# A change to a kernel

A Trainium2 kernel in raw Bass. Each change is traced through the code before it is run; then its result is given, and at the end why.

## The inputs

From the reference program:

~~~python
D_MODEL = 2048
BATCH = 1
SEQ = 256
DEPTH = 1
N_MIXERS = 3
D_FF = 4 * D_MODEL
D_PLE = 256
NORM_EPS = 1e-6
LN_EPS = 1e-5
NEG = -1e30
NSA_HEADS = 16
NSA_KV_HEADS = 4
NSA_HPG = NSA_HEADS // NSA_KV_HEADS
NSA_HEAD_DIM = D_MODEL // NSA_HEADS
NSA_CMP_LEN = 32
NSA_CMP_STRIDE = 16
NSA_CMP_HIDDEN = NSA_HEAD_DIM
NSA_SEL_LEN = 64
NSA_SEL_TOPK = 16
NSA_SEL_LOCAL = 2
NSA_WINDOW = 512
NSA_Q_BLOCK = 32
NSA_FORCE = 1e9
NSA_IN_WIDTH = NSA_HEADS * NSA_HEAD_DIM + 6 * NSA_KV_HEADS * NSA_HEAD_DIM + 3 * NSA_HEADS
CONV_WIDTH = 31
CONV_INNER = D_MODEL
GLA_HEADS = 4
GLA_DK = D_MODEL // 2 // GLA_HEADS
GLA_DV = D_MODEL // GLA_HEADS
GLA_GATE_RANK = 16
GLA_GATE_NORM = 16.0
GLA_CHUNK = 64
GLA_IN_WIDTH = 2 * GLA_HEADS * GLA_DK + 2 * GLA_HEADS * GLA_DV + GLA_GATE_RANK
MIX_WIDTH = D_MODEL
BLOCK = 128
EPS = 1e-6
SWA_HEADS = 16
SWA_KV_HEADS = 2
SWA_HEAD_DIM = 64
SWA_GROUP = SWA_HEADS // SWA_KV_HEADS
WINDOW = 128
REL_BUCKETS = 32
REL_MAX_DIST = 128
MLA_HEADS = 8
def setup_inputs(seed=0):
    out = dict(first_inputs(seed))
    for name, value in second_inputs(seed + 1).items():
        if name != "x":
            out[name + "_2"] = value
    return out
def setup_inputs(seed=0):
    import zlib
    import numpy as np
    out = dict(_drawn_inputs(seed))
    spreads = {}
    factors = {'norm_mix': 8.0,
     'norm_ffn': 3.435,
     'norm_ple': 200.0,
     'norm_final': 2.675,
     'nsa_cmp_pos_k': 8.0,
     'nsa_cmp_pos_v': 8.0,
     'b_mod_2': 3.643,
     'attn_norm_g_2': 8.0,
     'swa_sinks_2': 26.67,
     'rel_bias_2': 3.228,
     'mla_q_norm_g_2': 8.0,
     'mla_kv_norm_g_2': 8.0,
     'mlp_norm_g_2': 6.149,
     'final_norm_g_2': 21.9}
    for name, (base, spread) in spreads.items():
        noise = np.random.default_rng([zlib.crc32(name.encode()), seed]).standard_normal(out[name].shape)
        drawn = base * np.exp(spread * noise) if base else spread * noise
        out[name] = __import__('jax').numpy.asarray(drawn.astype(out[name].dtype))
    for name, factor in factors.items():
        out[name] = (out[name] * factor).astype(out[name].dtype)
    return out
~~~

## The kernel

This version passes the check below. Parts that the changes do not touch are left out, as marked.

~~~python
from contextlib import ExitStack, contextmanager
import concourse.bass as bass
from concourse import mybir
import numpy as np
F32 = mybir.dt.float32
F32R = mybir.dt.float32r
BF16 = mybir.dt.bfloat16
ALU = mybir.AluOpType
ACT = mybir.ActivationFunctionType
AX = mybir.AxisListType
P = 128
S = 256
D = 2048
T = S // P
KC = D // P
BANKS = KC // 2
NW = 512
NG = D // NW
# ... lines 19 to 22 left out
NSA_HEADS, NSA_G, DH = 16, 4, 128
HPG = NSA_HEADS // NSA_G
CMP_LEN, CMP_STRIDE = 32, 16
N_CMP = (S - CMP_LEN) // CMP_STRIDE + 1
CPAD = 32
SWA_HEADS, SWA_KV, SWA_D, WINDOW, BUCKETS = 16, 2, 64, 128, 32
MLA_HEADS, Q_RANK, KV_RANK, NOPE, ROPE, VD = 8, 384, 128, 128, 64, 128
QK = NOPE + ROPE
GT = 3 * P
# ... lines 32 to 35 left out
PARTS = 4
ROWS = P // PARTS
# ... lines 38 to 40 left out
    def at(self, sem, ahead=0):
        v = self.n.get(sem, 0) + ahead
        return self.reg * self.per[sem] + v if self.reg is not None and self.per.get(sem) else v
    def next(self, sem, k=1):
        self.n[sem] = self.n.get(sem, 0) + k
        return self.at(sem)
@contextmanager
def loop(engine, counts, trips, per):
    before = dict(counts.n)
# ... lines 50 to 57 left out
def program(nc, a):
    with ExitStack() as ctx:
# ... lines 60 to 88 left out
        G = area(16384)
        U = area(43008)
# ... lines 91 to 98 left out
        vcmp = place("vcmp", [P, NSA_HEADS, DH], at=G)
        cprob = place("cprob", [P, T, NSA_HEADS, CPAD], at=G + 8192)
        cprobT = place("cprobT", [P, NSA_G, S], at=G + 12288)
# ... lines 102 to 105 left out
        vtok = place("vtok", [P, 2, T, NW], at=U + 32768)
        xn = place("xn", [P, T, D], at=U)
# ... lines 108 to 130 left out
        ident = place("ident", [P, P])
# ... lines 132 to 144 left out
        norm = place("norm", [P, 3, 4])
        affine = place("affine", [P, KC])
# ... lines 147 to 151 left out
        COL = dict(mix=0, ffn=16, ple=32, attn=48, mlp=64, q=80, kv=83, b=P, k=P + 96, v=2 * P, c=2 * P + CMP_LEN)
# ... lines 153 to 155 left out
        tmp = place("tmp", [P, 2, S], at=work)
        ps = ctx.enter_context(nc.psum_tensor("ps", [P, 8, 512], F32))
        modrow = place("modrow", [6 * KC, P], at=work + 4096)
        rows_scratch = nc.dram_tensor("modulation_rows", [6 * KC, P], F32).ap()
        scratch = nc.dram_tensor("bias_by_distance", [SWA_HEADS, 2, GT], F32R).ap()
        def sem(name):
            return ctx.enter_context(nc.semaphore(name))
        landed = [sem(f"landed{i}") for i in range(SLOTS)]
        upper_ready, lower_ready, step_used = sem("upper_ready"), sem("lower_ready"), sem("step_used")
        direct_used = sem("direct_used")
        half_copied, evacuated = sem("half_copied"), sem("evacuated")
# ... lines 167 to 173 left out
        rows_turned, cols_ready, c_sigmoid, c_ready = sem("rows_turned"), sem("cols_ready"), sem("c_sigmoid"), sem("c_ready")
        bias_placed, bias_sum, bias_table, bias_stored = sem("bias_placed"), sem("bias_sum"), sem("bias_table"), sem("bias_stored")
        h_ready, squares, squares_v, mean_ready = sem("h_ready"), sem("squares"), sem("squares_v"), sem("mean_ready")
# ... lines 177 to 182 stand in the diff
        scaled_a, scaled_v, turned, x_upper, x_ready = sem("scaled_a"), sem("scaled_v"), sem("turned"), sem("x_upper"), sem("x_ready")
        mod_cols = sem("mod_cols")
        gain_landed, p_landed, p_turned, p_upper, p_ready = sem("gain_landed"), sem("p_landed"), sem("p_turned"), sem("p_upper"), sem("p_ready")
# ... lines 186 to 189 left out
        cmp_out, cmp_stored = sem("cmp_out"), sem("cmp_stored")
# ... lines 191 to 194 left out
        c_scores, c_shifted, c_exp, c_scaled, c_turned, c_prob = sem("c_scores"), sem("c_shifted"), sem("c_exp"), sem("c_scaled"), sem("c_turned"), sem("c_prob")
        scores, bias_ready, exps, prob_ready = sem("scores"), sem("bias_ready"), sem("exps"), sem("prob_ready")
# ... lines 197 to 202 stand in the diff
        v_stored = sem("v_stored")
        pads_ready, krope_ready, kv_done = sem("pads_ready"), sem("krope_ready"), sem("kv_done")
# ... lines 205 to 225 left out
            return [(0, 2, 0, n), (2, 2, 0, n)]
        def gate_view(t, g, branch):
# ... lines 228 to 233 stand in the diff
            return (1 + j // 2, j % 2) if kind == "nsa" else (1 + j % 2, j // 2)
        def late_scores(sb, kind):
# ... lines 236 to 241 left out
        def _(sp):
# ... lines 243 to 249 left out
            def unit(src, K, N, frees=(lower_ready, 2)):
# ... lines 251 to 255 left out
                sp.dma_start(dst, src).then_inc(landed[slot], 16)
            def mod_unit(row, col):
# ... lines 258 to 261 left out
                src = w_mod[row, col].rearrange("(m b) (q n) -> b q m n", b=ROWS, q=PARTS)
                for m in range(PARTS):
                    sp.dma_start(modraw[:, slot, m * NW:(m + 1) * NW], src[:, :, m, :]).then_inc(mod_landed[slot], 16)
# ... lines 265 to 362 left out
        def _(pool):
            c = Counts()
            def link(op):
                op.then_inc(pool_step, 1)
                pool.wait_ge(pool_step, c.next(pool_step))
# ... lines 368 to 414 left out
            for i in range(4):
                for part in range(2):
                    src = bass.AP(scratch.tensor, (8 * i + part) * GT, [[1, P], [2 * GT, 4], [1, 2 * P]])
                    pool.dma_start(toes[:, part, i], src).then_inc(toe_landed[i], 16)
            pool.wait_ge(pv_done, len(NSA_JOBS) + 4)
            for m, gain in ((2, gain1), (5, gain2)):
                src = bass.AP(rows_scratch.tensor, m * D, [[0, P], [1, D]])
# ... lines 422 to 425 left out
        def _(act):
            c = Counts()
            st = dict(unit=0, step=0)
            def link(op):
                op.then_inc(act_step, 1)
                act.wait_ge(act_step, c.next(act_step))
            def split(K, N, spec, first):
# ... lines 433 to 443 left out
                src = slot_view(raw, slot, K, N)[:, k0:k0 + nk, n0:n0 + nn]
# ... lines 445 to 456 left out
            def group_summed(ahead):
                act.wait_ge(step_used, c.at("steps", -ahead))
            def none(ahead):
                c.next("groups")
            def copy_half(parity):
                def f(ahead):
                    group_summed(ahead)
                    act.wait_ge(evacuated, c.at("groups"))
                    nc.scalar.activation(half[:], ps[:, 4 * parity:4 * parity + 4, S:2 * S],
                                         ACT.Copy).then_inc(half_copied, 1)
                    c.next("groups")
                return f
            def first_half(ahead):
                group_summed(ahead)
                nc.scalar.activation(half[:], ps[:, 0:4, S:2 * S], ACT.Copy).then_inc(half_copied, 1)
                c.next("groups")
            def upper_hidden(g):
                def f(ahead):
                    act.wait_ge(squared, c.next(squared))
                    nc.scalar.activation(hidden[:, 4 * g:4 * g + 4, 0, :], summed[:],
                                         ACT.Copy).then_inc(hidden_upper, 1)
# ... lines 478 to 483 left out
            def squares_ahead(load_roots=True):
                if load_roots:
                    link(nc.scalar.activation(norm[:, 1, 2:3], eps[:, 0:1], ACT.Sqrt))
                if st_groups():
                    act.wait_ge(evacuated, c.at("groups"))
                for i, (o, n) in enumerate(PIECES[:-1]):
                    square(0, i, o, n, act_step)
            def root():
                act.wait_ge(mean_ready, c.next(mean_ready))
                nc.scalar.activation(norm[:, 1, 0:2], norm[:, 0, 0:2], ACT.Sqrt, bias=eps[:, 0:1],
                                     scale=1.0 / D).then_inc(rms_ready, 1)
# ... lines 495 to 499 left out
            def root_of(t):
                act.wait_ge(mean_ready, c.next(mean_ready))
                nc.scalar.activation(norm[:, 1, t:t + 1], norm[:, 0, t:t + 1], ACT.Sqrt, bias=eps[:, 0:1],
                                     scale=1.0 / D).then_inc(rms_ready, 1)
                c.next(rstd_ready)
            def square_sum(g):
                def f(ahead):
                    act.wait_ge(evacuated, c.at("groups"))
                    square(0, g, g * NW, NW, h_squared)
                return f
            def square_gained(g):
                def f(ahead):
                    act.wait_ge(gained, g + 1)
                    square(0, g, g * NW, NW, act_step, sumsq2)
                    if g == NG - 2:
                        square(1, g, g * NW, NW, act_step, sumsq2)
                return f
            def roots_of_both():
                act.wait_ge(mean_ready, c.next(mean_ready))
                nc.scalar.activation(norm[:, 1, 0:2], norm[:, 0, 0:2], ACT.Sqrt, bias=eps[:, 1:2], scale=1.0 / D)
                nc.scalar.activation(norm[:, 1, 2:4], norm[:, 0, 2:4], ACT.Sqrt, bias=eps[:, 0:1],
                                     scale=1.0 / D).then_inc(rms_ready, 1)
                c.next(rstd_ready)
            def rescale(norms):
                for t in range(T):
                    if t:
                        act.wait_ge(scaled_v, 4 * norms)
                    nc.scalar.activation(h[:, t, :], h[:, t, :], ACT.Copy,
                                         scale=norm[:, 2, 2 + t:3 + t]).then_inc(h_rescaled, 1)
            def to_features(gain, shift=None, ahead=SLOTS, behind_scales=None, behind=None):
                if not behind:
                    act.wait_ge(rstd_ready, c.at(rstd_ready))
                b0 = 4 * ((st_groups() + 1) % 2)
                def scale(q):
                    nc.scalar.activation(xn[:, 0, q * NW:(q + 1) * NW], h[:, 0, q * NW:(q + 1) * NW], ACT.Copy,
                                         scale=norm[:, 2, 0:1]).then_inc(scaled_a, 1)
                if not behind:
                    scale(0)
                    scale(1)
                if behind_scales:
                    behind_scales()
                for b in range(BANKS):
                    if b in (1, 3) and not behind:
                        scale((b + 3) // 2)
# ... lines 544 to 551 stand in the diff
                            op = nc.scalar.activation(xs[:, k, 0, :], src, ACT.Identity, scale=gain[:, k:k + 1],
                                                      bias=shift[:, k:k + 1])
                    op.then_inc(x_upper, 1)
# ... lines 555 to 560 left out
            def all_evacuated():
                act.wait_ge(evacuated, c.at("groups"))
# ... lines 563 to 565 left out
            link(nc.scalar.activation(norm[:, 1, 2:3], eps[:, 0:1], ACT.Sigmoid))
# ... lines 567 to 569 left out
            def tile_squares(t, half_):
                def f():
                    if t == 0:
                        if half_ == 0:
                            act.wait_ge(x_first, 16)
                        for i in range(2):
                            act.wait_ge(x_landed[2 * half_ + i], 16)
                    o = half_ * 2 * NW
                    nc.scalar.activation(summed[:].rearrange("p a s -> p (a s)"), h[:, t, o:o + 2 * NW], ACT.Square,
                                         accum_out=sumsq[:, t, half_:half_ + 1]).then_inc(in_squares, 1)
                    act.wait_ge(in_squares, c.next(in_squares))
# ... lines 581 to 596 left out
                def f(ahead):
                    act.wait_ge(hidden_folded, i + 1)
                    nc.scalar.activation(csig[:], ps[:, 2, P:P + NSA_G * N_CMP], ACT.Sigmoid).then_inc(cmp_sigmoid, 1)
                return f
            def hidden_copy(i):
                def f(ahead):
                    act.wait_ge(layer_used, 2 * i + 2)
                    nc.scalar.activation(hsum[:], ps[:, 2, 0:P], ACT.Copy).then_inc(hidden_copied, 1)
                return f
            def gates_half(ahead):
                group_summed(ahead)
                nc.scalar.activation(gsum[:, 0, :], ps[0:48, 4, S:2 * S], ACT.Copy).then_inc(gate_half, 1)
# ... lines 609 to 615 left out
            def scores_out(ahead):
                act.wait_ge(bias_stored, 16)
                act.wait_ge(c_rows, 1)
                nc.scalar.activation(crows[:].rearrange("p u n -> p (u n)"), ps[:, 6:8, :].rearrange("p b n -> p (b n)"),
                                     ACT.Copy).then_inc(c_copied, 1)
            def pause(ahead):
                pass
            group([hidden_copy(0), gates_half, hidden_sigmoid(0), gates_sigmoid, pause, scores_out])
            hidden_copy(1)(0)
            hidden_sigmoid(1)(0)
# ... lines 626 to 637 stand in the diff
                    act.wait_ge(bias_ready, c.next(bias_ready))
                    for j in range(HPG):
                        if kind == "swa" and j == 1:
# ... lines 641 to 645 left out
                        b, half_ = late_place(kind, j)
                        src = ps[:, sb, P * j:P * j + P] if t == 0 else ps[:, sb + b, S * half_:S * half_ + S]
                        o = P * HPG * t + w * j
                        col = HPG * t + j
                        op = nc.scalar.activation(prob[:, n % 2, o:o + w], src, ACT.Exp,
                                                  bias=stat[:, 1, n % 2, col:col + 1], scale=scale,
                                                  accum_out=stat[:, 2, n % 2, col:col + 1])
                    op.then_inc(exps, 1)
            def job_turned(n, kind):
# ... lines 655 to 658 left out
                nc.scalar.activation(probT[:, n % 2, :], ps[:, tb:tb + 3, :].rearrange("p b n -> p (b n)"),
                                     ACT.Copy).then_inc(probT_ready, 1)
# ... lines 661 to 667 left out
            def attention(jobs, base, scale_of, after_first=None, ahead_of_last=0):
                for n in range(len(jobs) + 2):
# ... lines 670 to 680 left out
                    if n >= 2:
                        part = mix_parts(jobs, n - 2, base)
                        if part:
                            k, m, src = part
                            act.wait_ge(pv_done, base + n - 1)
                            nc.scalar.activation(xs[:, k:k + m, 0, :], src, ACT.Copy).then_inc(mix_upper, 1)
# ... lines 687 to 690 left out
            def pin_upper(ahead):
                act.wait_ge(p_turned, 1)
                nc.scalar.activation(pin[:, :, 0, :], ps[:, 2, :].rearrange("p (k s) -> p k s", s=S),
                                     ACT.Copy).then_inc(p_upper, 1)
# ... lines 695 to 697 left out
            def upper_pair(b, bank):
                act.wait_ge(turned, c.next(turned))
                for k in (2 * b, 2 * b + 1):
                    op = nc.scalar.activation(xs[:, k, 0, :], ps[:, bank, S * (k % 2):S * (k % 2) + S], ACT.Copy,
                                              scale=vcol[:, COL["ffn"] + k:COL["ffn"] + k + 1])
                op.then_inc(x_upper, 1)
            def tile_squares(t, half_):
                o = half_ * 2 * NW
                nc.scalar.activation(summed[:].rearrange("p a s -> p (a s)"), h[:, t, o:o + 2 * NW], ACT.Square,
                                     accum_out=sumsq[:, t, half_:half_ + 1]).then_inc(row_squares, 1)
                act.wait_ge(row_squares, c.next(row_squares))
            def raw_features():
                for s in range(8):
                    split(4, NW, std_steps(NW)[s % 2], s % 2 == 0)
                    if s == 2:
                        none(0)
                        bank = 4 * (st_groups() % 2) + 2
# ... lines 715 to 762 left out
                def f(ahead):
                    group_summed(ahead)
                    act.wait_ge(evacuated, c.at("groups"))
                    b = 4 * (c.n["groups"] % 2)
                    nc.scalar.activation(half[:].rearrange("p (t a) s -> p t (a s)", t=T), ps[:, b:b + 2, :],
                                         ACT.Sigmoid).then_inc(ple_gate, 1)
                    c.next("groups")
# ... lines 770 to 802 left out
            def latent_roots(ahead):
                act.wait_ge(lat_squares, 1)
                nc.scalar.activation(norm[:, 1, 0:2], norm[:, 0, 0:2], ACT.Sqrt, bias=eps[:, 0:1], scale=1.0 / Q_RANK)
                nc.scalar.activation(norm[:, 1, 2:4], norm[:, 0, 2:4], ACT.Sqrt, bias=eps[:, 0:1],
                                     scale=1.0 / KV_RANK).then_inc(lat_rms, 1)
            def latent_upper(ahead):
                for k in range(4):
                    act.wait_ge(lat_turned, k // 2 + 1)
                    dst = cqs[:, k, 0, :] if k < 3 else ckvs[:, 0, 0, :]
                    op = nc.scalar.activation(dst, ps[:, 2 + k // 2, S * (k % 2):S * (k % 2) + S], ACT.Copy,
                                              scale=vcol[:, COL["q"] + k:COL["q"] + k + 1])
# ... lines 814 to 880 left out
        def _(dve):
            c = Counts()
            st = dict(unit=0, step=0, mod=0)
            def link(op):
                op.then_inc(dve_step, 1)
                dve.wait_ge(dve_step, c.next(dve_step))
            def split(K, N, spec, first):
# ... lines 888 to 891 left out
                src = slot_view(raw, slot, K, N)[:, k0:k0 + nk, n0:n0 + nn]
# ... lines 893 to 933 left out
            def group_summed(ahead):
                dve.wait_ge(step_used, c.at("steps", -ahead))
            def done(op):
                op.then_inc(evacuated, 1)
                c.next("groups")
            def own_before():
                if c.n.get("groups", 0):
                    dve.wait_ge(evacuated, c.at("groups"))
            def columns_out(parity, dst):
                def f(ahead):
                    dve.wait_ge(half_copied, c.next(half_copied))
                    done(nc.vector.tensor_tensor(dst, ps[:, 4 * parity:4 * parity + 4, 0:S], half[:], ALU.add))
                return f
            def square(parity):
                def f(ahead):
                    dve.wait_ge(half_copied, c.next(half_copied))
                    done(nc.vector.tensor_tensor(summed[:], ps[:, 4 * parity:4 * parity + 4, 0:S], half[:], ALU.add))
                    own_before()
                    nc.vector.scalar_tensor_tensor(summed[:], summed[:], 0.0, summed[:], ALU.max,
                                                   ALU.mult).then_inc(squared, 1)
                return f
            def lower_hidden(g):
                def f(ahead):
                    dve.wait_ge(hidden_upper, c.next(hidden_upper))
                    nc.vector.tensor_tensor(hidden[:, 4 * g:4 * g + 4, 1, :], summed[:],
                                            hidden[:, 4 * g:4 * g + 4, 0, :], ALU.subtract).then_inc(hidden_ready, 1)
# ... lines 960 to 963 left out
                def f(ahead):
                    group_summed(ahead)
                    hv = h[:, :, g * NW:(g + 1) * NW]
                    own_before()
                    if row_scale is not None:
                        for t in range(T):
                            op = nc.vector.scalar_tensor_tensor(hv[:, t], ps[:, 4 * parity + t, :], row_scale[:, t:t + 1], hv[:, t],
                                                                ALU.mult, ALU.add)
                        done(op)
                        return
                    if gain is None:
                        done(nc.vector.tensor_tensor(hv, rows_of(parity), hv, ALU.add))
                        return
                    gv = gain[:, g * NW:(g + 1) * NW].unsqueeze(1).to_broadcast([P, T, NW])
                    sv = half[:].rearrange("p (t a) s -> p t (a s)", t=T)
                    link(nc.vector.tensor_tensor(sv, rows_of(parity), gv, ALU.mult))
                    done(nc.vector.tensor_tensor(hv, sv, hv, ALU.add))
                return f
            def copy_rows(parity, dst):
                def f(ahead):
                    group_summed(ahead)
                    done(nc.vector.tensor_copy(dst, rows_of(parity)[:, :, 0:dst.shape[-1]]))
                return f
            def square_piece(i, junk, sem_):
                o, n = PIECES[i]
                v = h[:, 1, o:o + n]
                nc.vector.tensor_tensor_reduce(junk[:, 0:n], v, v, 1.0, 0.0, ALU.mult, ALU.add,
# ... lines 991 to 997 left out
            def mean(pieces):
                dve.wait_ge(squares, c.next(squares))
                nc.vector.tensor_reduce(norm[:, 0, 0:2], sumsq[:, :, 0:pieces], AX.X, ALU.add).then_inc(mean_ready, 1)
                dve.wait_ge(rms_ready, c.next(rms_ready))
                nc.vector.reciprocal(norm[:, 2, 0:2], norm[:, 1, 0:2]).then_inc(rstd_ready, 1)
# ... lines 1003 to 1007 left out
            def scale_tile(shift=None, gain=None):
                for q in range(4):
                    nc.vector.tensor_scalar(xn[:, 1, q * NW:(q + 1) * NW], h[:, 1, q * NW:(q + 1) * NW],
                                            norm[:, 2, 1:2], None, ALU.mult).then_inc(scaled_v, 1)
                if shift is not None:
                    nc.vector.scalar_tensor_tensor(affine[:], shift[1], 1.0, gain, ALU.add, ALU.mult).then_inc(mod_cols, 1)
# ... lines 1014 to 1031 stand in the diff
                    if shift is not None:
                        dve.wait_ge(x_ready, c.at(x_ready, b + 1))
                    if b >= ahead:
# ... lines 1035 to 1037 left out
                    if mods is not None and b in mods:
                        add_mod(mods[b])
                c.next(x_ready, BANKS)
            def mean_of(t):
                nc.vector.tensor_reduce(norm[:, 0, t:t + 1], sumsq[:, t, 0:len(PIECES)], AX.X, ALU.add).then_inc(mean_ready, 1)
                dve.wait_ge(rms_ready, c.next(rms_ready))
                nc.vector.reciprocal(norm[:, 2, t:t + 1], norm[:, 1, t:t + 1]).then_inc(rstd_ready, 1)
                dve.wait_ge(rstd_ready, c.next(rstd_ready))
            def final_norm(gain, bank):
# ... lines 1047 to 1052 left out
                for t in range(T):
# ... lines 1054 to 1059 left out
                    nc.vector.tensor_tensor(hv, sv, hv, ALU.add).then_inc(tile_added, 1)
# ... lines 1061 to 1067 left out
                    nc.vector.tensor_scalar(h[:, t, o1:o], h[:, t, o1:o], norm[:, 2, t:t + 1], None, ALU.mult).then_inc(out_v, 1)
# ... lines 1069 to 1081 left out
            def input_factor(ahead):
                dve.wait_ge(in_squares, 2 * T)
                nc.vector.tensor_reduce(norm[:, 0, 0:2], sumsq[:, :, 0:2], AX.X, ALU.add).then_inc(mean_ready, 1)
# ... lines 1085 to 1102 left out
            def bias_table_out():
                dve.wait_ge(bias_flipped, 1)
                dve.wait_ge(bias_placed, 1)
                src = ps[0:SWA_HEADS, 4, P:2 * P]
                nc.vector.tensor_copy(table[:, 1, P:2 * P], src).then_inc(bias_upper, 1)
# ... lines 1108 to 1110 left out
                def f(ahead):
                    dst = heads[:, bass.ds(i * 4, 4), :]
                    columns_out(parity, dst)(ahead)
                    factored(i)
# ... lines 1115 to 1122 left out
            def values_out(dst):
                def f(ahead):
                    group_summed(ahead)
                    for t in range(T):
                        op = nc.vector.tensor_scalar(dst[:, t], ps[:, t, :], norm[:, 2, t:t + 1], None, ALU.mult)
                    done(op)
                return f
# ... lines 1130 to 1136 left out
                def f(ahead):
                    own_before()
                    link(nc.vector.memset(what, 0.0))
# ... lines 1140 to 1143 left out
            def blocks(i, half_):
                def f(ahead):
                    src = heads[:, 16 + 4 * i:20 + 4 * i, :].rearrange("p g (m b) -> p g m b", b=CMP_STRIDE)
                    dst = blk[:, CMP_STRIDE * half_:CMP_STRIDE * (half_ + 1), 0:NSA_G * N_CMP].rearrange("p l (g n) -> p g n l", n=N_CMP)
                    o = COL["kv"[i]] + CMP_STRIDE * half_
                    for g in range(NSA_G):
                        op = nc.vector.tensor_tensor(dst[:, g], src[:, g, half_:half_ + N_CMP],
                                                     vcol[:, o:o + CMP_STRIDE].unsqueeze(1).to_broadcast([P, N_CMP, CMP_STRIDE]),
                                                     ALU.add)
                    if half_:
                        op.then_inc(blk_ready, 1)
                return f
            def hidden_silu(i):
                def f(ahead):
                    dve.wait_ge(cmp_sigmoid, i + 1)
                    nc.vector.tensor_tensor(hid[:, :, 3 * CPAD:3 * CPAD + N_CMP],
                                            ps[:, 2, P:P + NSA_G * N_CMP].rearrange("p (g n) -> p g n", n=N_CMP),
                                            csig[:], ALU.mult).then_inc(hid_ready, 1)
                return f
            def keys_out(ahead):
                dve.wait_ge(direct_used, 1)
                nc.vector.tensor_copy(kcmp[:].rearrange("p g n -> p (g n)"), ps[:, 3, 0:P]).then_inc(cmp_stored, 1)
# ... lines 1166 to 1170 left out
            values_out(vtok[:, 0])(1)
            def gates_sum(ahead):
                dve.wait_ge(gate_half, 1)
                done(nc.vector.tensor_tensor(gsum[:, 1, :], ps[0:48, 4, 0:S], gsum[:, 0, :], ALU.add))
# ... lines 1175 to 1180 left out
            for t in range(T):
                for j in range(HPG):
                    src = ps[:, 6 + t, P * j:P * j + P].rearrange("p (g n) -> p g n", n=CPAD)[:, :, 0:N_CMP]
                    dst = cprob[:, t].rearrange("p (g j) n -> p g j n", g=NSA_G)[:, :, j, 0:N_CMP]
                    op = nc.vector.scalar_tensor_tensor(
                        dst, src, DH ** -0.5, cmask[:, 0, t].unsqueeze(1).to_broadcast([P, NSA_G, N_CMP]), ALU.mult, ALU.add)
            link(op)
            link(nc.vector.tensor_reduce(cstat[:, 0, :], flat, AX.X, ALU.max))
# ... lines 1189 to 1195 stand in the diff
                link(nc.vector.reciprocal(cstat[:, 2, :], cstat[:, 1, :]))
                dve.wait_ge(gate_ready, 1)
                dve.wait_ge(bias_stored, 16)
# ... lines 1199 to 1201 left out
                for t in range(T):
                    op = nc.vector.tensor_tensor(cprob[:, t, :, 0:N_CMP], cprob[:, t, :, 0:N_CMP],
                                                 cmask[:, 1, t].unsqueeze(1).to_broadcast([P, NSA_HEADS, N_CMP]), ALU.mult)
# ... lines 1205 to 1221 stand in the diff
                    return
                dve.wait_ge(mix_upper, c.next(mix_upper))
                if kind == "swa":
                    k, w, src = 2 * i, 2, ps[:, 6 + i % 2, :].rearrange("p (c s) -> p c s", s=S)
                else:
                    k, w = (4 * i if kind == "nsa" else 8 + 4 * i), 4
                    src = ps[:, 6:8, :].rearrange("p b (c s) -> p (b c) s", s=S)
                nc.vector.tensor_tensor(xs[:, k:k + w, 1, :], src, xs[:, k:k + w, 0, :],
                                        ALU.subtract).then_inc(mix_ready, 1)
            SCORE_SCALE = {"nsa": DH ** -0.5, "swa": 1.0, "mla": QK ** -0.5}
            def maxima(job, m, t):
# ... lines 1233 to 1235 left out
                src = ps[:, sb, :].rearrange("p (h k) -> p h k", k=P) if t == 0 else late_scores(sb, kind)
                top = stat[:, 0, par, HPG * t:HPG * t + HPG]
                tops = top if t == 0 or kind == "nsa" else top.rearrange("p (c b) -> p c b", b=2)
                link(nc.vector.tensor_reduce(tops, src, AX.X, ALU.max))
                minus = stat[:, 1, par, HPG * t:HPG * t + HPG]
                if kind == "swa":
# ... lines 1242 to 1244 left out
                    nc.vector.tensor_tensor(stat[:, 4, par, HPG * t:HPG * t + HPG], sinks[:, heads_], minus,
                                            ALU.add).then_inc(sink_ready, 1)
# ... lines 1247 to 1314 left out
            def raw_features(p0, mods):
                bank = 4 * ((p0 + NG - 1) % 2) + 2
# ... lines 1317 to 1397 left out
                def f(ahead):
                    sv, hv = half[:].rearrange("p (t a) s -> p t (a s)", t=T), h[:, :, g * NW:(g + 1) * NW]
                    dve.wait_ge(ple_gate, c.next(ple_gate))
                    link(nc.vector.tensor_tensor(sv, sv, embed[:, :, g * NW:(g + 1) * NW], ALU.mult))
                    done(nc.vector.tensor_tensor(hv, sv, hv, ALU.add))
# ... lines 1403 to 1409 left out
                def f(ahead):
                    own_before()
                    square_sums(g, sumsq)
                    dve.wait_ge(gain_landed, 16)
                    dve.wait_ge(h_squared, g + 1)
                    hv = h[:, :, g * NW:(g + 1) * NW]
                    nc.vector.tensor_tensor(hv, hv, gainrow[:, g * NW:(g + 1) * NW].unsqueeze(1).to_broadcast([P, T, NW]),
                                            ALU.mult).then_inc(gained, 1)
                    if g < NG - 2:
                        dve.wait_ge(gained, g + 1)
                        square_sums(g, sumsq2)
# ... lines 1421 to 1459 left out
                def f(ahead):
                    dve.wait_ge(half_copied, c.next(half_copied))
                    done(nc.vector.tensor_tensor(dst, ps[:, 4 * parity:4 * parity + 4, 0:S], half[:], ALU.add))
                    own_before()
                    link(nc.vector.tensor_scalar(dst, dst, SWA_D ** -0.5, None, ALU.mult))
# ... lines 1465 to 1471 left out
                def f(ahead):
                    if t == 0:
                        copy_rows(1 - p0, tok[:, :, NW:832])(ahead)
                        own_before()
                    for i, (o, n) in enumerate(LATENTS):
                        op = nc.vector.tensor_tensor_reduce(half_flat[:, 0:n], tok[:, t, o:o + n], tok[:, t, o:o + n], 1.0, 0.0,
                                                            ALU.mult, ALU.add, norm[:, 0, 2 * i + t:2 * i + t + 1])
                        if t and i:
                            op.then_inc(lat_squares, 1)
                            dve.wait_ge(lat_squares, 1)
                        else:
                            link(op)
# ... lines 1484 to 1556 left out
            shift = (modcol[:, 3, :], modcol[:, 4, :])
# ... lines 1558 to 1563 left out
        def _(pe):
# ... lines 1565 to 1637 left out
            def group_raw(form, x):
                p = st["par"] = (st["par"] + 1) % 2
                b0 = 4 * (1 - p)
                c.next("groups")
                def turn(b):
                    if b == 0:
                        pe.wait_ge(x_first, 16)
                    else:
                        pe.wait_ge(x_landed[b // 2], 16)
                    for k in (2 * b, 2 * b + 1):
                        for t in range(T):
                            o = S * (k % 2) + t * P
                            op = nc.tensor.transpose(ps[:, b0 + b % 4, o:o + P], h[:, t, k * P:(k + 1) * P], ident[:])
                    op.then_inc(turned, 1)
                turn(0)
                keep_running(4)
                turn(1)
                turn_c()
                keep_running(1)
                for s in range(8):
                    pe.wait_ge(x_ready, s + 1)
# ... lines 1659 to 1662 left out
                    for b in (2, 3) if s == 0 else (s + 3,) if s < 5 else ():
                        turn(b)
            def group_turned(form, norms, filler=None):
                p = st["par"] = (st["par"] + 1) % 2
                b0 = 4 * (1 - p)
                if filler is None:
                    if c.n.get("groups", 0):
# ... lines 1670 to 1685 stand in the diff
                    c.next("groups")
                for s in range(8):
# ... lines 1688 to 1693 stand in the diff
                pe.wait_ge(mod_added, wait)
                pe.wait_ge(evacuated, c.at("groups", before))
                for i in range(PARTS):
                    op = nc.tensor.transpose(ps[:, 2, i * P:(i + 1) * P], modacc[:, i * P:(i + 1) * P], ident[:])
                op.then_inc(mod_summed, 1)
            def keep_running(count):
                for _ in range(count):
                    mm(ps[:, 3, 0:P], flip[:], ident[:], start=True, stop=True)
# ... lines 1702 to 1704 left out
            nc.tensor.transpose(ps[:, 1, 0:KC], vrow[0:KC, 0, :], ident[0:KC, 0:KC]).then_inc(mix_turned, 1)
            def turn_c():
                pe.wait_ge(c_spread, 1)
                nc.tensor.transpose(ps[:, 6, 0:PARTS * KC], vrow[0:PARTS * KC, 4, :],
                                    ident[0:PARTS * KC, 0:PARTS * KC]).then_inc(c_turned_in, 1)
            def turn_vectors():
                pe.wait_ge(wide_ready, 1)
                pe.wait_ge(evacuated, 1)
                for t in range(T):
                    op = nc.tensor.transpose(ps[:, 1, t * P:(t + 1) * P], rstd_wide[:, t, :], ident[:])
                op.then_inc(wide_turned, 1)
                pe.wait_ge(rows_landed, 16 * 9)
                for j, n in ((0, 84), (1, P), (2, CMP_LEN)):
                    op = nc.tensor.transpose(ps[:, 0, j * P:j * P + n], vrow[0:n, j, :], ident[0:n, 0:n])
# ... lines 1719 to 1746 left out
            def fold_hidden(i):
                def f():
                    pe.wait_ge(hidden_copied, i + 1)
                    out = ps[:, 2, P:P + NSA_G * N_CMP]
                    mm(out, hsum[:], ident[:, 0:NSA_G * N_CMP], start=True, stop=False)
                    mm(out, hsum[:], ident[:, 64:64 + NSA_G * N_CMP], start=False, stop=True).then_inc(hidden_folded, 1)
                return f
            def compressed_keys():
# ... lines 1755 to 1757 left out
                mm(ps[:, 3, 0:P], w, hid[:, :, 3 * CPAD:4 * CPAD], start=True, stop=True).then_inc(direct_used, 1)
            def compressed_scores():
                pe.wait_ge(cmp_stored, 1)
# ... lines 1761 to 1793 left out
            def compressed_values():
                pe.wait_ge(c_shifted, 1)
                w = second_w[:, 1, :]
                pe.wait_ge(hid_ready, 2)
                for g in range(NSA_G):
                    if g == 2:
                        pe.wait_ge(evacuated, c.at("groups"))
                    for j in range(HPG):
                        op = mm(ps[:, (6, 7, 0, 1)[g], j * DH:(j + 1) * DH], hid[:, g, (3 - j) * CPAD:(7 - j) * CPAD], w,
                                start=True, stop=True)
                    if g % 2:
                        op.then_inc(direct_used, 1)
            def score(n, kind, i, b):
# ... lines 1807 to 1809 left out
                for t in range(T):
# ... lines 1811 to 1813 left out
                    if n == len(NSA_JOBS) and t == 1:
                        pe.wait_ge(evacuated, c.at("groups"))
                    outs = []
                    for j in range(HPG):
                        bank, half_ = late_place(kind, j)
# ... lines 1819 to 1857 left out
                    op.then_inc(scores, 1)
            def turn_probs(n, kind):
                tb = banks_of(kind)[1]
# ... lines 1861 to 1866 stand in the diff
                    nc.tensor.transpose(ps[:, bank, o:o + P], p[:, P * j:P * j + P], ident[:])
                    nc.tensor.transpose(ps[:, bank, o + P:o + S], p[:, 512 + S * j:512 + S * j + P], ident[:])
                    op = nc.tensor.transpose(ps[:, tb + 2, P * j:P * j + P], p[:, 512 + S * j + P:512 + S * j + S], ident[:])
# ... lines 1870 to 1875 stand in the diff
                    c.next(mix_ready)
                for j in range(HPG):
                    hh = HPG * i + j
# ... lines 1879 to 1883 left out
                    else:
                        out = ps[:, 6 + j // 2, S * (j % 2):S * (j % 2) + S]
                        first = j % 2 == 0 and not b
                        v = [vtok[:, b, kt, i * DH:(i + 1) * DH] if kind == "nsa" else vb[:, kt, hh, :] for kt in range(T)]
                    if kind == "nsa" and not b:
                        mm(out, vcmp[:, hh, :], cprobT[:, i, :], start=first, stop=False, skip_group_check=True)
# ... lines 1890 to 1905 left out
            def product_behind(jobs, base, ready_at, second_at, also={}):
# ... lines 1907 to 1914 left out
                    turn_probs(base + last, jobs[last][0])
                def behind_second():
                    mix(base + last, *jobs[last])
# ... lines 1918 to 1930 stand in the diff
                pe.wait_ge(p_landed, 16)
                for k in range(2):
                    for t in range(T):
                        o = S * k + t * P
                        op = nc.tensor.transpose(ps[:, 2, o:o + P], prow[:, t, k * P:(k + 1) * P], ident[:])
# ... lines 1936 to 1941 left out
            def turn_raw(b):
                def f():
                    pe.wait_ge(evacuated, last_out if b >= 6 else last_out - 1 if b >= 4 else last_out - 2)
                    if b >= 2:
                        pe.wait_ge(x_ready, BANKS + b - 1)
                    for k in (2 * b, 2 * b + 1):
                        for t in range(T):
                            o = S * (k % 2) + t * P
                            op = nc.tensor.transpose(ps[:, raw_bank + b % 2, o:o + P], h[:, t, k * P:(k + 1) * P], ident[:])
                    op.then_inc(turned, 1)
                return f
            def features_ready(s):
                pe.wait_ge(x_ready, BANKS + s + 1)
# ... lines 1955 to 1994 left out
            def last_embed():
                pe.wait_ge(evacuated, ffn_groups + 2)
                embed_group(q0 + 2)
            pe.wait_ge(evacuated, ffn_groups - 1)
# ... lines 1999 to 2002 left out
            pe.wait_ge(evacuated, ffn_groups)
# ... lines 2004 to 2110 left out
def shape_constants():
    half_ = ROPE // 2
# ... lines 2113 to 2136 left out
~~~

## The check

Each version is built for the chip and then run in the instruction-level simulator with its race detector on. The run must end, and the outputs must be finite and agree with the reference within bounds. A version can fail by a data race, a semaphore race, a deadlock, NaN or inf, wrong values, a read of memory that it has not written, or a refusal by the build. The simulator fills memory that was never written with NaN and refuses most reads of bytes that still belong to an earlier tile. The race detector takes semaphore waits and drains, with what follows from them, as order. Queue order serves between TensorE's matmuls and transposes, except in the row-tile case below; on another engine it does not order a compute instruction's write after an earlier compute instruction's read, whatever the distance. It also counts as data races, when nothing orders them, two engines on one PSUM bank and 32-partition quadrant, reads included; two matmuls from different row tiles of one tiling mode into one bank and quadrant; and two Pool instructions in which different Q7 cores both read or both write the same 16 partitions, the cores being counted from each operand's start partition. A wait on an engine's compute instruction covers its earlier compute instructions. Most reads of SBUF or PSUM bytes last written under another tensor's name are refused, padding included.

## Change 1, to the kernel above

~~~diff
--- before.py
+++ after.py
@@ -177,6 +177,7 @@
         rms_ready, rstd_ready = sem("rms_ready"), sem("rstd_ready")
         h_squared, gained, h_rescaled = sem("h_squared"), sem("gained"), sem("h_rescaled")
         row_squares, row_scales = sem("row_squares"), sem("row_scales")
+        first_upper, first_shifted = sem("first_upper"), sem("first_shifted")
         tile_summed, embed_out = sem("tile_summed"), sem("embed_out")
         tile_done, tile_added, early_squares, pregained = sem("tile_done"), sem("tile_added"), sem("early_squares"), sem("pregained")
         out_a, out_v = sem("out_a"), sem("out_v")
@@ -197,6 +198,7 @@
         prob_turned, probT_ready, mixed, mix_upper, mix_ready = sem("prob_turned"), sem("probT_ready"), sem("mixed"), sem("mix_upper"), sem("mix_ready")
         bias_column, bias_flipped, bias_upper = sem("bias_column"), sem("bias_flipped"), sem("bias_upper")
         sink_ready, kn_first = sem("sink_ready"), sem("kn_first")
+        values_stored = sem("values_stored")
         toe_landed = [sem(f"toe_landed{i}") for i in range(4)]
         sink_gap = sem("sink_gap")
         lat_squares, lat_rms, lat_scaled, lat_turned, lat_upper, lat_ready = sem("lat_squares"), sem("lat_rms"), sem("lat_scaled"), sem("lat_turned"), sem("lat_upper"), sem("lat_ready")
@@ -228,6 +230,8 @@
             return gates[:, t, :].rearrange("p (h b) -> p h b", b=3)[:, HPG * g:HPG * g + HPG, branch]
         NSA_JOBS = [("nsa", g, b) for g in range(NSA_G) for b in range(2)]
         LATE_JOBS = [("swa", i, 0) for i in range(4)] + [("mla", i, 0) for i in range(2)]
+        def crossed_place(k):
+            return (k, 0) if k < 2 else ((k // 2 + 1) % 4, k % 2)
         def banks_of(kind):
             return (3, 0) if kind == "nsa" else (0, 3)
         def late_place(kind, j):
@@ -544,8 +548,14 @@
                     if b == 0 and shift is not None:
                         act.wait_ge(mod_cols, c.next(mod_cols))
                     act.wait_ge(turned, c.next(turned))
+                    if b == 1 and shift is not None:
+                        act.wait_ge(first_shifted, c.next(first_shifted))
                     for k in (2 * b, 2 * b + 1):
-                        src = ps[:, b0 + b % 4, S * (k % 2):S * (k % 2) + S]
+                        bank, half_ = (b % 4, k % 2) if shift is None else crossed_place(k)
+                        src = ps[:, b0 + bank, S * half_:S * half_ + S]
+                        if k == 1 and shift is not None:
+                            op.then_inc(first_upper, 1)
+                            act.wait_ge(first_shifted, c.next(first_shifted))
                         if shift is None:
                             op = nc.scalar.activation(xs[:, k, 0, :], src, ACT.Copy, scale=gain[:, k:k + 1])
                         else:
@@ -626,12 +636,19 @@
             direct_units()
             for _ in range(3):
                 none(0)
+            group_summed(0)
+            for t in range(T):
+                op = nc.scalar.activation(vtok[:, 1, t, :], ps[:, t, :], ACT.Copy, scale=norm[:, 2, t:t + 1])
+            op.then_inc(evacuated, 1)
             act.wait_ge(c_shifted, 1)
             cp = cprob[:].rearrange("p t h n -> p (t h) n")[:, :, 0:N_CMP]
             nc.scalar.activation(cp, cp, ACT.Exp).then_inc(c_exp, 1)
             def compressed_turned():
+                act.wait_ge(direct_used, 3)
+                nc.scalar.activation(vcmp[:, 8:16, :].rearrange("p h n -> p (h n)"), ps[:, 0:2, :].rearrange("p b n -> p (b n)"),
+                                     ACT.Copy).then_inc(values_stored, 1)
                 act.wait_ge(c_turned, 1)
-                nc.scalar.activation(cprobT[:].rearrange("p g s -> p (g s)"), ps[:, 1:3, :].rearrange("p b n -> p (b n)"),
+                nc.scalar.activation(cprobT[:].rearrange("p g s -> p (g s)"), ps[:, 6:8, :].rearrange("p b n -> p (b n)"),
                                      ACT.Copy).then_inc(c_prob, 1)
             def job_exps(n, kind, scale):
                 for t in range(T):
@@ -1014,18 +1031,30 @@
                     dve.wait_ge(mod_cols, c.next(mod_cols))
             def to_features(gain, shift=None, ahead=SLOTS - 1, mods=None, behind=None):
                 b0 = 4 * ((c.n.get("groups", 0) + 1) % 2)
+                def shifted(k):
+                    bank, half_ = crossed_place(k)
+                    return nc.vector.tensor_scalar(tmp[:, k % 2, :], ps[:, b0 + bank, S * half_:S * half_ + S], affine[:, k:k + 1],
+                                                   shift[0][:, k:k + 1], ALU.mult, ALU.add)
                 for b in range(BANKS):
-                    dve.wait_ge(x_upper, c.next(x_upper))
-                    for k in (2 * b, 2 * b + 1):
-                        src = ps[:, b0 + b % 4, S * (k % 2):S * (k % 2) + S]
-                        if shift is None:
+                    if shift is None:
+                        dve.wait_ge(x_upper, c.next(x_upper))
+                        for k in (2 * b, 2 * b + 1):
+                            src = ps[:, b0 + b % 4, S * (k % 2):S * (k % 2) + S]
                             op = nc.vector.scalar_tensor_tensor(xs[:, k, 1, :], src, gain[:, k:k + 1], xs[:, k, 0, :],
                                                                 ALU.mult, ALU.subtract)
-                        else:
-                            op = nc.vector.tensor_scalar(tmp[:, k % 2, :], src, affine[:, k:k + 1],
-                                                         shift[0][:, k:k + 1], ALU.mult, ALU.add)
+                    elif b == 0:
+                        dve.wait_ge(turned, c.at(x_ready, 1))
+                        shifted(1).then_inc(first_shifted, 1)
+                        dve.wait_ge(first_upper, c.next(first_upper))
+                        shifted(0).then_inc(first_shifted, 1)
+                        dve.wait_ge(first_shifted, c.next(first_shifted, 2))
+                        dve.wait_ge(x_upper, c.next(x_upper))
+                    else:
+                        dve.wait_ge(x_upper, c.next(x_upper))
+                        for k in (2 * b, 2 * b + 1):
+                            op = shifted(k)
+                        link(op)
                     if shift is not None:
-                        link(op)
                         op = nc.vector.tensor_tensor(xs[:, 2 * b:2 * b + 2, 1, :], tmp[:], xs[:, 2 * b:2 * b + 2, 0, :],
                                                      ALU.subtract)
                     op.then_inc(x_ready, 1)
@@ -1189,7 +1218,7 @@
             nc.vector.tensor_tensor(flat, flat, cstat[:, 0, :].unsqueeze(2).to_broadcast([P, T * NSA_HEADS, N_CMP]),
                                     ALU.subtract).then_inc(c_shifted, 1)
             hidden_silu(1)(0)
-            values_out(vtok[:, 1])(0)
+            c.next("groups")
             def compressed_probs():
                 dve.wait_ge(c_exp, 1)
                 link(nc.vector.tensor_reduce(cstat[:, 1, :], flat, AX.X, ALU.add))
@@ -1205,17 +1234,13 @@
                 link(op)
                 nc.vector.tensor_tensor(flat, flat, cstat[:, 2, :].unsqueeze(2).to_broadcast([P, T * NSA_HEADS, N_CMP]),
                                         ALU.mult).then_inc(c_scaled, 1)
-            def compressed_values(i):
-                def f():
-                    b = 6 * (1 - i)
-                    dve.wait_ge(direct_used, 1 + i + 1)
-                    nc.vector.tensor_copy(vcmp[:, 8 * i:8 * i + 8, :].rearrange("p h n -> p (h n)"),
-                                          ps[:, b:b + 2, :].rearrange("p b n -> p (b n)")).then_inc(cmp_stored, 1)
-                return f
+            def compressed_values():
+                dve.wait_ge(direct_used, 2)
+                nc.vector.tensor_copy(vcmp[:, 0:8, :].rearrange("p h n -> p (h n)"),
+                                      ps[:, 6:8, :].rearrange("p b n -> p (b n)")).then_inc(cmp_stored, 1)
             def both_ahead():
                 compressed_probs()
-                compressed_values(0)()
-                compressed_values(1)()
+                compressed_values()
             def mix_lower(jobs, n):
                 kind, i, b = jobs[n]
                 if kind == "nsa" and not b:
@@ -1670,16 +1695,18 @@
                         pe.wait_ge(evacuated, c.at("groups"))
                     c.next("groups")
                 scaled = 4 * (norms - 2)
+                crossed = norms >= 3
                 def turn(b):
                     if b % 2 == 0:
                         pe.wait_ge(scaled_a, scaled + b // 2 + 1)
                         pe.wait_ge(scaled_v, scaled + b // 2 + 1)
                     for k in (2 * b, 2 * b + 1):
                         for t in range(T):
-                            o = S * (k % 2) + t * P
-                            op = nc.tensor.transpose(ps[:, b0 + b % 4, o:o + P], xn[:, t, k * P:(k + 1) * P], ident[:])
+                            bank, half_ = crossed_place(k) if crossed else (b % 4, k % 2)
+                            o = S * half_ + t * P
+                            op = nc.tensor.transpose(ps[:, b0 + bank, o:o + P], xn[:, t, k * P:(k + 1) * P], ident[:])
                     op.then_inc(turned, 1)
-                for b in range(4):
+                for b in range(3 if crossed else 4):
                     turn(b)
                 if filler:
                     filler()
@@ -1688,6 +1715,8 @@
                     pe.wait_ge(x_ready, BANKS * norms + s + 1)
                     up, low = step(2, NW)
                     form(xs, p, s, up, low).then_inc(step_used, 1)
+                    if crossed and s == 0:
+                        turn(3)
                     if s + 4 < BANKS:
                         turn(s + 4)
             def sum_mod(wait, before=-1):
@@ -1861,6 +1890,8 @@
                 pe.wait_ge(prob_ready, n + 1)
                 if n:
                     pe.wait_ge(probT_ready, n)
+                else:
+                    pe.wait_ge(values_stored, 1)
                 for j in range(HPG):
                     bank, o = tb + j // 2, S * (j % 2)
                     p = prob[:, n % 2, :]
@@ -1870,6 +1901,8 @@
                 op.then_inc(prob_turned, 1)
             def mix(n, kind, i, b):
                 pe.wait_ge(probT_ready, n + 1)
+                if n == 0:
+                    pe.wait_ge(c_prob, 1)
                 if kind != "nsa" or not b:
                     if c.n.get(mix_ready, 0):
                         pe.wait_ge(mix_ready, c.at(mix_ready, -1 if kind == "swa" and i else 0))
@@ -1918,13 +1951,12 @@
                 group(tokens, xs, ready=ready, between={0: behind_first, second_at: behind_second, **also})
             def turn_compressed():
                 pe.wait_ge(c_scaled, 1)
-                pe.wait_ge(cmp_stored, 3)
+                pe.wait_ge(cmp_stored, 2)
                 for g in range(NSA_G):
                     for t in range(T):
-                        op = nc.tensor.transpose(ps[:, 1 + g // 2, S * (g % 2) + P * t:S * (g % 2) + P * t + P],
+                        op = nc.tensor.transpose(ps[:, 6 + g // 2, S * (g % 2) + P * t:S * (g % 2) + P * t + P],
                                                  cprob[:, t, HPG * g:HPG * g + HPG, :].rearrange("p h n -> p (h n)"), ident[:])
                 op.then_inc(c_turned, 1)
-                pe.wait_ge(c_prob, 1)
             pe.wait_ge(gate_ready, 1)
             attention(NSA_JOBS, 0, compressed_values, turn_compressed)
             def turn_inputs():
~~~

### Trace

1. Hunks in order.
- New semaphores `first_upper`, `first_shifted`, `values_stored`.
- `crossed_place(k)`: new bank map for shifted norms.
- ACT `to_features`: crossed source, waits on `first_shifted`, increment of `first_upper`.
- ACT takes over `vtok[:, 1]` from banks 0,1 (`evacuated`) and `vcmp[:, 8:16]` from banks 0:2; `cprobT` now read from banks 6:8.
- DVE `to_features`: `shifted(k)` into `tmp`, special path for b=0.
- DVE: `values_out(vtok[:, 1])` replaced by `c.next("groups")`; `compressed_values` keeps the first half only.
- PE `group_turned`: crossed banks, `turn(3)` moved behind step 0.
- PE `turn_probs` waits `values_stored`; `mix` waits `c_prob`; `turn_compressed` waits `cmp_stored` 2 and writes banks 6,7.

2. `crossed_place`, banks relative to b0: k=0→(0,0), k=1→(1,0), k=2,3→bank 2, k=4,5→bank 3, k=6,7→bank 0, k=8,9→1, k=10,11→2, k=12,13→3, k=14,15→0. Turn b≥1 writes bank (b+1)%4. All three engines use the same function. The call sites that pair `norms >= 3` with `shift is not None` are left out.

3. Handshake at b=0. DVE waits `turned` at `c.at(x_ready, 1)`; the printed sites raise `turned` and `x_ready` once per b, so this is turn 0 of the group, provided the omitted sites keep the counts equal. ACT reads bank 0 (k=0) while DVE reads bank 1 (`shifted(1)`): different banks. ACT k=1 waits `first_shifted` 1, so bank 1 is free; DVE `shifted(0)` waits `first_upper`, raised by ACT's k=0. Then ACT is on bank 1 and DVE on bank 0. `op.then_inc(first_upper, 1)` attaches to the k=0 op, which had no increment. Both engines count `first_shifted` by 2 per group; DVE alone raises it, in order. No cycle arises: DVE's first wait needs only PE.

4. `tmp` and the subtract. At b=0 `dve.wait_ge(first_shifted, c.next(first_shifted, 2))` covers both writes of `tmp`, and `x_upper` covers both `xs[:, k, 0]`. Rewriting `tmp` at b+1 follows `dve.wait_ge(x_ready, c.at(x_ready, b + 1))`. `affine` is covered by DVE's wait on `mod_cols` in `scale_tile`.

5. PE turns against readers. Turns 1,2 write banks 2,3 while ACT and DVE read 0,1. Turn 3 writes bank 0 after `pe.wait_ge(x_ready, BANKS * norms + s + 1)` at s=0, which follows all four b=0 reads. Turn 4 (bank 1) stands at the same point. Turn 5 (bank 2, s=1) follows `x_ready` of b=1; turn 6 (bank 3) b=2; turn 7 (bank 0, s=3) b=3, which read bank 0. `turned` still rises in order 0..7. For b≥1 DVE reads bank (b+1)%4 after `x_upper` of b, while ACT moves to (b+2)%4. ACT's b=3 on bank 0 follows DVE's `shifted(0)` by the wait at b=1. These reuses close.

6. `vtok[:, 1]` on ACT. PSUM source, SBUF output and pointer scale are legal for ScalarE. `group_summed(0)` is the same wait DVE used. ACT's own `groups` count was already advanced by `none(0)`; DVE keeps its count by `c.next("groups")`. PE's `compressed_values` writes banks 0,1 at g=2 behind `pe.wait_ge(evacuated, c.at("groups"))`, now met by ACT's op on t=1, which covers t=0.

7. Can `evacuated` now be met out of order? It gains a second engine as source. ACT's increment is N; increment N−1 is DVE's last earlier `done`, and the printed code shows `values_out(vtok[:, 0])` and `gates_sum` as candidates. ACT's `gates_sigmoid` and lines 1175–1180 are left out. Ahead of the new op ACT runs `hidden_sigmoid(1)(0)`, `direct_units()` and `group_summed(0)`. `gates_sigmoid` depends on the result of DVE's `gates_sum`, so the passing code must order it after `gates_sum`, and it precedes the new op on ACT. Three `none(0)` calls follow, though, so further DVE evacuations may lie between; whether ACT is ordered behind them rests on omitted lines. The next DVE increment N+1 comes after attention, inside which PE waits for N in `compressed_values`.

8. Deadlock? The new ACT block stands before `act.wait_ge(c_shifted, 1)` and needs only `step_used`, which PE raises before attention without `c_exp`. `compressed_turned` waits `direct_used` 3: PE raises 1 in `compressed_keys`, 2 at g=1, 3 at g=3, needing `c_shifted`, `hid_ready` 2 and `evacuated` N, all raised earlier. Where PE's `attention` places `turn_probs(0)` against `turn_compressed` is left out; `values_stored` is raised before ACT's `c_turned` wait, so either order proceeds once ACT reaches the function.

9. Banks 6,7. PE g=0,1 write them after `c_shifted`, which follows DVE's linked reads of the scores. DVE copies them after `direct_used` 2 and raises `cmp_stored`: 1 from `keys_out`, 2 here, so `pe.wait_ge(cmp_stored, 2)` is exact and orders the transposes after the copy. ACT reads them after `c_turned`. `mix` at n=0 writes `ps[:, 6 + j // 2]` only behind `c_prob` 1. ACT on banks 0:2 and DVE on 6:8 do not collide.

10. Banks 0–2. `banks_of("nsa")` gives tb=0, so `turn_probs(0)` writes banks 0,1,2. ACT's read of 0,1 is covered by `values_stored`. Bank 2 was last read by DVE's `hidden_silu(1)`, covered by `hid_ready` 2. Scores use sb=3 with banks 4,5 (`late_place` gives 1,2), clear of both.

11. Removed waits. The dropped `cmp_stored` 3 covered `vcmp[:, 8:16]`; PE reads it in `mix` at i=2,3, after `values_stored` and `c_prob`. The dropped `c_prob` wait returns in `mix`, the reader of `cprobT`. `vcmp` (G, 16×128×4 = 8192 bytes) ends where `cprob` begins at G+8192, which ends at G+12288 (2×16×32×4 = 4096). Is ACT's write of `vcmp[:, 8:16]` ordered after earlier tenants of G? It waits `direct_used` 3, the same wait the DVE copy had (1+1+1), though it loses DVE's own history; the other tenants are left out. ACT's `vtok[:, 1]` at U+32768 overlaps no byte of `xn` (2×2048×4 = 16384 bytes from U). Its reader, PE's `mix`, follows the `evacuated` wait.

12. Weighing. The crossed banks, the handshake and the moved copies each close on a printed wait. The riskiest new memory access is turn 3 into bank 0, closed by `pe.wait_ge(x_ready, BANKS * norms + s + 1)` at s=0. The open point is ACT's increment of `evacuated` beside DVE's earlier ones, a possible semaphore race that the printed lines neither prove nor exclude; a smaller one is ACT's use of `norm[:, 2]` and of G without DVE's history. No printed line shows a certain fault, so the forecast is a pass, with a semaphore race as the likeliest alternative.

Verdict before the run: it passes the check (chance of passing: 62 in 100).

### Result

The version passed the check. It also gave the right result on a Trainium2 chip.

## Why change 1 passed

A near version failed with a data race:

~~~text
PsumBankConflict: PSUM bank conflict (core 0): DVE READ(ps) and the earlier PE WRITE(ps) both use PSUM bank 1, partitions 0-31, and nothing orders them: the earlier instruction is PE instruction #6166 and engine DVE is only synchronized with PE instructions through #6162.
Prior Instruction I-13324 :  PE Matmult out=[dt.float32@ps_set+896:[[4096, 128], [1, 128]]] in=[dt.float32@ident_102_set:[[128, 128], [1, 128]], dt.float32@xn_78_set+2432:[[4096, 128], [1, 128]]] start_tensor_calc=True stop_tensor_calc=True is_transpose=True tile_size=(128, 128) tile_position=(0, 0)  update:S[turned]++1
[cut]
~~~

From that version to this one (the hunks that bear on the fault; 2 others are left out):

~~~diff
--- before.py
+++ after.py
@@ -231,4 +231,6 @@
         NSA_JOBS = [("nsa", g, b) for g in range(NSA_G) for b in range(2)]
         LATE_JOBS = [("swa", i, 0) for i in range(4)] + [("mla", i, 0) for i in range(2)]
+        def crossed_place(k):
+            return (k, 0) if k < 2 else ((k // 2 + 1) % 4, k % 2)
         def banks_of(kind):
             return (3, 0) if kind == "nsa" else (0, 3)
@@ -550,5 +552,5 @@
                         act.wait_ge(first_shifted, c.next(first_shifted))
                     for k in (2 * b, 2 * b + 1):
-                        bank, half_ = (b % 4, k % 2) if shift is None or b >= 2 else (k % 2, k // 2)
+                        bank, half_ = (b % 4, k % 2) if shift is None else crossed_place(k)
                         src = ps[:, b0 + bank, S * half_:S * half_ + S]
                         if k == 1 and shift is not None:
@@ -1030,5 +1032,6 @@
             def to_features(gain, shift=None, ahead=SLOTS - 1, mods=None, behind=None):
                 b0 = 4 * ((c.n.get("groups", 0) + 1) % 2)
-                def shifted(k, bank, half_):
+                def shifted(k):
+                    bank, half_ = crossed_place(k)
                     return nc.vector.tensor_scalar(tmp[:, k % 2, :], ps[:, b0 + bank, S * half_:S * half_ + S], affine[:, k:k + 1],
                                                    shift[0][:, k:k + 1], ALU.mult, ALU.add)
@@ -1701,9 +1703,9 @@
                     for k in (2 * b, 2 * b + 1):
                         for t in range(T):
-                            bank, half_ = (k % 2, k // 2) if crossed and b < 2 else (b % 4, k % 2)
+                            bank, half_ = crossed_place(k) if crossed else (b % 4, k % 2)
                             o = S * half_ + t * P
                             op = nc.tensor.transpose(ps[:, b0 + bank, o:o + P], xn[:, t, k * P:(k + 1) * P], ident[:])
                     op.then_inc(turned, 1)
-                for b in range(4):
+                for b in range(3 if crossed else 4):
                     turn(b)
                 if filler:
@@ -1714,7 +1716,7 @@
                     up, low = step(2, NW)
                     form(xs, p, s, up, low).then_inc(step_used, 1)
+                    if crossed and s == 0:
+                        turn(3)
                     if s + 4 < BANKS:
-                        if crossed and s == 0:
-                            pe.wait_ge(x_ready, BANKS * norms + 2)
                         turn(s + 4)
             def sum_mod(wait, before=-1):
~~~

At b=0 of a shifted norm, DVE reads PSUM after only `dve.wait_ge(turned, c.at(x_ready, 1))`, which likely names turn 0 (the equal counts rest on omitted lines). Meanwhile PE issues turns 1 and 2 with no wait for that read; turn 2 waits on DVE only for `scaled_v`, which `scale_tile` raises. The version holds because `crossed_place` puts k=0,1 in banks 0,1 and sends k=2,3 to bank 2 and k=4,5 to bank 3. Bank 0 is next written by `turn(3)` under `if crossed and s == 0:`, and bank 1 by `turn(4)`, both behind `pe.wait_ge(x_ready, BANKS * norms + s + 1)`.

The near version used `(k % 2, k // 2) if crossed and b < 2`, so turn 1 wrote k=3 into bank 1, second half. The message fits: `xn` offset 2432 = 2048 + 3×128 is t=1, k=3; `ps` offset 896 = 512 + 256 + 128 is bank 1. It is four PE instructions past #6162, one turn. The DVE read is likely `shifted(1, 1, 0)`, columns 0:256, disjoint from the write.

The rule is in the message and in the Trainium skill, "PSUM — Partial Sum Buffer": two engines on one bank and quadrant collide even at different addresses. The same `turned` wait stands in the passing version; the bank map protects it.

The trace in hindsight. The forecast was right. Step 5 decided it: "Turns 1,2 write banks 2,3 while ACT and DVE read 0,1", with turns 3 and 4 behind `x_ready` at s=0. Step 12 ranked turn 3 as riskiest; the near version broke at turn 1, which step 5 had closed.

One detail of step 11 is false: U+32768 is where `vtok` starts, and `vtok[:, 1]` starts T × NW = 1024 elements later. Its conclusion that no byte of `xn` is overlapped still holds.

Steps 2, 3, 7, 8 and 11 rested on left-out lines, as did step 6's claim on ACT's `groups` count. The pass settles, for the checker, the open points of step 12: ACT's increment of `evacuated` raised no semaphore race, and ACT's use of `norm[:, 2]` and of G raised no data race. The chip run shows a right result, not these orders.

To carry over. When a PSUM reader is moved to wait on an earlier PE increment, list every PE write that can issue after that increment and compare banks and quadrants, not columns; each must land in another bank or quadrant or wait for the reader.
